# MoE expert outputs: compact row layout in DRAM, prefix sums of expert counts, and indirect stores issued from GpSimd

A Trainium2 kernel in raw Bass, reviewed for correctness before it was run.

## The reference

~~~python
import jax, jax.numpy as jnp
from jax import lax
import numpy as np
D_MODEL = 1024
BATCH = 1
SEQ = 512
DEPTH = 1
GRID_W = 64
MLA_HEADS = 8
MLA_NOPE = 64
MLA_ROPE = 32
MLA_V = 64
MLA_QK = MLA_NOPE + MLA_ROPE
Q_LORA = 256
KV_LORA = 128
MLA_WIDTH = MLA_HEADS * MLA_V
ROPE_THETA = 10000.0
Q_BLOCK = 128
NA_HEADS = 8
NA_DH = 64
NA_WIDTH = NA_HEADS * NA_DH
NA_KR_MAX = 8
NA_KC = 16
MIX_WIDTH = MLA_WIDTH + NA_WIDTH
OFF_CQ = 0
OFF_CKV = OFF_CQ + Q_LORA
OFF_KPE = OFF_CKV + KV_LORA
OFF_NA = OFF_KPE + MLA_ROPE
IN_COLS = OFF_NA + 3 * NA_WIDTH
N_GROUPS = 4
EXPERTS_PER_GROUP = 4
N_EXPERTS = N_GROUPS * EXPERTS_PER_GROUP
TOP_K_IN_GROUP = 2
D_EXPERT = 256
EPS = 1e-6
kernel_name = 'hybrid_mla_natten_hiermoe_encoder'
def rms_norm(x, g):
    xf = x.astype(jnp.float32)
    y = xf * lax.rsqrt(jnp.mean(xf * xf, axis=-1, keepdims=True) + EPS)
    return (y * g.astype(jnp.float32)).astype(x.dtype)
def rope_2d_tables(seq):
    t = jnp.arange(seq)
    row = (t // GRID_W).astype(jnp.float32)
    col = (t % GRID_W).astype(jnp.float32)
    n_freq = MLA_ROPE // 4
    inv = ROPE_THETA ** (-jnp.arange(n_freq, dtype=jnp.float32) / n_freq)
    ang_r = row[:, None] * inv[None, :]
    ang_c = col[:, None] * inv[None, :]
    return (jnp.cos(ang_r), jnp.sin(ang_r), jnp.cos(ang_c), jnp.sin(ang_c))
def _rotate(x, cos, sin):
    x1, x2 = jnp.split(x, 2, axis=-1)
    return jnp.concatenate([x1 * cos - x2 * sin, x2 * cos + x1 * sin], axis=-1)
def apply_rope_2d(x, tabs):
    cos_r, sin_r, cos_c, sin_c = [t.astype(x.dtype) for t in tabs]
    xr, xc = jnp.split(x, 2, axis=-1)
    return jnp.concatenate([_rotate(xr, cos_r, sin_r), _rotate(xc, cos_c, sin_c)], axis=-1)
def mla_mix(c_q, c_kv, k_pe, g_q_a, w_q_b, g_kv_a, w_kv_b, g_q, g_k, tabs):
    B, S, _ = c_q.shape
    q = (rms_norm(c_q, g_q_a) @ w_q_b).reshape(B, S, MLA_HEADS, MLA_QK)
    kv = (rms_norm(c_kv, g_kv_a) @ w_kv_b).reshape(B, S, MLA_HEADS, MLA_NOPE + MLA_V)
    q_nope, q_pe = q[..., :MLA_NOPE], q[..., MLA_NOPE:]
    k_nope, v = kv[..., :MLA_NOPE], kv[..., MLA_NOPE:]
    scale = MLA_QK ** -0.5
    q_nope = rms_norm(q_nope, g_q[:MLA_NOPE]) * scale
    q_pe = apply_rope_2d(rms_norm(q_pe, g_q[MLA_NOPE:]), [t[:, None, :] for t in tabs]) * scale
    k_nope = rms_norm(k_nope, g_k[:MLA_NOPE])
    k_pe = apply_rope_2d(rms_norm(k_pe, g_k[MLA_NOPE:]), tabs)
    nb = S // Q_BLOCK
    qn_b = q_nope.reshape(B, nb, Q_BLOCK, MLA_HEADS, MLA_NOPE).transpose(1, 0, 2, 3, 4)
    qp_b = q_pe.reshape(B, nb, Q_BLOCK, MLA_HEADS, MLA_ROPE).transpose(1, 0, 2, 3, 4)
    def attend(blk):
        qn, qp = blk
        s = (jnp.einsum('bqhd,bkhd->bhqk', qn, k_nope)
             + jnp.einsum('bqhr,bkr->bhqk', qp, k_pe)).astype(jnp.float32)
        p = jax.nn.softmax(s, axis=-1).astype(v.dtype)
        return jnp.einsum('bhqk,bkhd->bqhd', p, v)
    o = lax.map(attend, (qn_b, qp_b))
    return o.transpose(1, 0, 2, 3, 4).reshape(B, S, MLA_WIDTH)
def na_mix(q, k, v, g_q, g_k, rpb):
    B, S, H, dh = q.shape
    rows = S // GRID_W
    kr = min(NA_KR_MAX, rows)
    q = rms_norm(q, g_q) * (dh ** -0.5)
    k = rms_norm(k, g_k)
    qg = q.reshape(B, rows, GRID_W, H, dh).transpose(1, 0, 2, 3, 4)
    kg = k.reshape(B, rows, GRID_W, H, dh)
    vg = v.reshape(B, rows, GRID_W, H, dh)
    cols = jnp.arange(GRID_W)
    cs = jnp.clip(cols - NA_KC // 2, 0, GRID_W - NA_KC)
    col_mask = (cols[None, :] >= cs[:, None]) & (cols[None, :] < cs[:, None] + NA_KC)
    dc = jnp.clip(cols[None, :] - cols[:, None], -(NA_KC - 1), NA_KC - 1) + NA_KC - 1
    rpb_c = rpb[:, :, dc]
    neg = jnp.finfo(jnp.float32).min
    def attend_row(args):
        r, q_row = args
        rs = jnp.clip(r - kr // 2, 0, rows - kr)
        k_band = lax.dynamic_slice_in_dim(kg, rs, kr, axis=1)
        v_band = lax.dynamic_slice_in_dim(vg, rs, kr, axis=1)
        dr = rs + jnp.arange(kr) - r + NA_KR_MAX - 1
        bias = jnp.take(rpb_c, dr, axis=1).transpose(0, 2, 1, 3)
        s = jnp.einsum('bchd,bijhd->bhcij', q_row, k_band).astype(jnp.float32)
        s = jnp.where(col_mask[:, None, :], s + bias.astype(jnp.float32)[None], neg)
        p = jax.nn.softmax(s.reshape(B, H, GRID_W, kr * GRID_W), axis=-1)
        p = p.reshape(B, H, GRID_W, kr, GRID_W).astype(v.dtype)
        return jnp.einsum('bhcij,bijhd->bchd', p, v_band)
    o = lax.map(attend_row, (jnp.arange(rows), qg))
    return o.transpose(1, 0, 2, 3, 4).reshape(B, S, H * dh)
def hier_moe(h, w_rg, b_rg, w_re, b_re, w_gate, w_up, w_down):
    B, S, _ = h.shape
    hf = h.astype(jnp.float32)
    p_g = jax.nn.softmax(hf @ w_rg.astype(jnp.float32) + b_rg.astype(jnp.float32), axis=-1)
    pg_top, g_idx = lax.top_k(p_g, 1)
    le = (hf @ w_re.astype(jnp.float32) + b_re.astype(jnp.float32)).reshape(
        B, S, N_GROUPS, EXPERTS_PER_GROUP)
    g_onehot = jax.nn.one_hot(g_idx[..., 0], N_GROUPS, dtype=jnp.float32)
    le_sel = jnp.sum(le * g_onehot[..., None], axis=2)
    p_e = jax.nn.softmax(le_sel, axis=-1)
    pe_top, e_idx = lax.top_k(p_e, TOP_K_IN_GROUP)
    wts = pg_top * pe_top / jnp.sum(pe_top, axis=-1, keepdims=True)
    eid = g_idx * EXPERTS_PER_GROUP + e_idx
    combine = jnp.sum(jax.nn.one_hot(eid, N_EXPERTS, dtype=jnp.float32) * wts[..., None], axis=-2)
    a = jnp.einsum('bsd,edf->bsef', h, w_gate)
    u = jnp.einsum('bsd,edf->bsef', h, w_up)
    hid = jax.nn.silu(a) * u * combine[..., None].astype(h.dtype)
    return jnp.einsum('bsef,efd->bsd', hid, w_down)
def setup_inputs(seed: int = 0) -> dict:
    key = jax.random.key(seed)
    ks = jax.random.split(key, 24)
    L, D = DEPTH, D_MODEL
    f32 = jnp.float32
    def nrm(k, shape, scale):
        return jax.random.normal(k, shape, f32) * scale
    def gain(k, shape):
        return 1.0 + 0.05 * jax.random.normal(k, shape, f32)
    return {
        'x': jax.random.normal(ks[0], (BATCH, SEQ, D), f32),
        'g_mix_norm': gain(ks[1], (L, D)),
        'w_in': nrm(ks[2], (L, D, IN_COLS), D ** -0.5),
        'g_q_a': gain(ks[3], (L, Q_LORA)),
        'w_q_b': nrm(ks[4], (L, Q_LORA, MLA_HEADS * MLA_QK), Q_LORA ** -0.5),
        'g_kv_a': gain(ks[5], (L, KV_LORA)),
        'w_kv_b': nrm(ks[6], (L, KV_LORA, MLA_HEADS * (MLA_NOPE + MLA_V)), KV_LORA ** -0.5),
        'g_mla_q': gain(ks[7], (L, MLA_QK)),
        'g_mla_k': gain(ks[8], (L, MLA_QK)),
        'g_na_q': gain(ks[9], (L, NA_DH)),
        'g_na_k': gain(ks[10], (L, NA_DH)),
        'na_rpb': nrm(ks[11], (L, NA_HEADS, 2 * NA_KR_MAX - 1, 2 * NA_KC - 1), 0.1),
        'g_mla_out': gain(ks[12], (L, MLA_WIDTH)),
        'g_na_out': gain(ks[13], (L, NA_WIDTH)),
        'w_out': nrm(ks[14], (L, MIX_WIDTH, D), MIX_WIDTH ** -0.5),
        'g_ffn_norm': gain(ks[15], (L, D)),
        'w_router_group': nrm(ks[16], (L, D, N_GROUPS), D ** -0.5),
        'b_router_group': nrm(ks[17], (L, N_GROUPS), 0.01),
        'w_router_expert': nrm(ks[18], (L, D, N_EXPERTS), D ** -0.5),
        'b_router_expert': nrm(ks[19], (L, N_EXPERTS), 0.01),
        'w_gate': nrm(ks[20], (L, N_EXPERTS, D, D_EXPERT), D ** -0.5),
        'w_up': nrm(ks[21], (L, N_EXPERTS, D, D_EXPERT), D ** -0.5),
        'w_down': nrm(ks[22], (L, N_EXPERTS, D_EXPERT, D), D_EXPERT ** -0.5),
    }
def reference(x, g_mix_norm, w_in, g_q_a, w_q_b, g_kv_a, w_kv_b, g_mla_q, g_mla_k,
              g_na_q, g_na_k, na_rpb, g_mla_out, g_na_out, w_out, g_ffn_norm,
              w_router_group, b_router_group, w_router_expert, b_router_expert,
              w_gate, w_up, w_down):
    B, S, _ = x.shape
    tabs = rope_2d_tables(S)
    for l in range(DEPTH):
        h = rms_norm(x, g_mix_norm[l])
        proj = h @ w_in[l]
        c_q = proj[..., OFF_CQ:OFF_CKV]
        c_kv = proj[..., OFF_CKV:OFF_KPE]
        k_pe = proj[..., OFF_KPE:OFF_NA]
        na = proj[..., OFF_NA:].reshape(B, S, 3, NA_HEADS, NA_DH)
        o_a = mla_mix(c_q, c_kv, k_pe, g_q_a[l], w_q_b[l], g_kv_a[l], w_kv_b[l],
                      g_mla_q[l], g_mla_k[l], tabs)
        o_b = na_mix(na[:, :, 0], na[:, :, 1], na[:, :, 2], g_na_q[l], g_na_k[l], na_rpb[l])
        mixed = jnp.concatenate([rms_norm(o_a, g_mla_out[l]), rms_norm(o_b, g_na_out[l])], axis=-1)
        x = x + mixed @ w_out[l]
        h2 = rms_norm(x, g_ffn_norm[l])
        x = x + hier_moe(h2, w_router_group[l], b_router_group[l], w_router_expert[l],
                         b_router_expert[l], w_gate[l], w_up[l], w_down[l])
    return x
_drawn_inputs = setup_inputs
def setup_inputs(seed=0):
    import zlib
    import numpy as np
    out = dict(_drawn_inputs(seed))
    spreads = {}
    factors = {'b_router_group': 16.044, 'b_router_expert': 8.0}
    for name, (base, spread) in spreads.items():
        noise = np.random.default_rng([zlib.crc32(name.encode()), seed]).standard_normal(out[name].shape)
        drawn = base * np.exp(spread * noise) if base else spread * noise
        out[name] = __import__('jax').numpy.asarray(drawn.astype(out[name].dtype))
    for name, factor in factors.items():
        out[name] = (out[name] * factor).astype(out[name].dtype)
    return out
~~~

## The kernel before

This version passed the check below.

Parts that the change does not touch are left out, as marked.

~~~python
import math
import numpy as np
import concourse.bass as bass
from concourse import mybir
from contextlib import ExitStack
P = 128
SEQ, D_MODEL = 512, 1024
T = SEQ // P
KD = D_MODEL // P
GRID_W = 64
ROWS = SEQ // GRID_W
TCOLS = GRID_W // T
ROPE_BASE = 10000.0
H = 8
NOPE, ROPE, DV = 64, 32, 64
QK = NOPE + ROPE
Q_LORA, KV_LORA = 256, 128
LAT = Q_LORA + KV_LORA + ROPE
DH = 64
NAW = H * DH
IN_COLS = LAT + 3 * NAW
KR_MAX, KC = 8, 16
RPB_R, RPB_C = 2 * KR_MAX - 1, 2 * KC - 1
RPB_N = H * RPB_R * RPB_C
RPB_PAD = 8
RB_RUN = (ROWS - 1) * RPB_C + 2 * KC
HALF = P // 2
WIN = [(max(P * t - HALF, 0), min(P * t + P + HALF, SEQ)) for t in range(T)]
G, EPG = 4, 4
E = G * EPG
F = 256
EPS = 1e-6
NEG = -1.0e30
C_MIX, C_LAT, C_OUT, C_FFN = 0, 8, 11, 19
C_QG, C_KG, C_NQ, C_NK = 27, 28, 29, 30
C_FFN2 = 31
NCOL = 39
R_QPE, R_KPE, R_INVN, R_INVQ, R_BIAS = 0, 32, 64, 67, 70
NROW = R_BIAS + G + E
CAP = SEQ
K_TRI, K_ONE, K_CNT, K_E, K_BASE, K_DIG = 0, P, 2 * P, 3 * P, 3 * P + E, 3 * P + 2 * E
NK = K_DIG + 3 * T
PASSES = SEQ // P
FAR = 1 << 20
TOP = 2
def build(nc, x, cols_d, rows_d, rope_d, ident_d, rpb_d, consts_d, w_in, w_qb, w_kvb, w_out, w_r,
          w_gate, w_up, w_down, out):
    fp32 = mybir.dt.float32
    ALU = mybir.AluOpType
    ACT = mybir.ActivationFunctionType
    bf16 = mybir.dt.bfloat16
    i32, u32 = mybir.dt.int32, mybir.dt.uint32
    AX = mybir.AxisListType
    ctx = ExitStack()
    with ctx:
        def sem(name):
            return ctx.enter_context(nc.semaphore(name))
        KB = 256
        arena = ctx.enter_context(nc.sbuf_tensor("arena", [P, 204 * KB], fp32))
        small = ctx.enter_context(nc.sbuf_tensor("small", [P, 980], fp32))
# ... lines 61 to 96 left out
        PT = [at(199, 4, P), at(201, 4, P)]
# ... lines 98 to 119 left out
        pos = [0]
        def sm(*shape):
            n = math.prod(shape)
            a = small[:, pos[0]:pos[0] + n]
# ... lines 124 to 133 left out
        ms_lat = sm(T, 3)
        rs_lat = sm(T, 3)
        ms_na = sm(2, T, H)
        rs_na = sm(2, T, H)
        ms_qk = sm(T, 3, H)
        rs_qk = sm(T, 3, H)
        mhalf = sm(32)
        kpr = sm(T, ROPE)
        rope_tmp = at(60, H * ROPE)
        kpe_tmp = sm(ROPE)
        logits = sm(T, E)
        wts = sm(T, TOP)
        slots = sm(T, TOP).bitcast(i32)
        most = sm(1)
        most_i = sm(1).bitcast(i32)
        tok_i = sm(E).bitcast(i32)
        tok_f = sm(2, E)
        digits = sm(3 * T // 2).bitcast(bf16)
        nmax = sm(2, H)
        ssum = sm(2, 2, H)
        rsum = sm(2, 2, H)
        ms_x1 = sm(T)
        rs_x1 = sm(T)
        ms_o = sm(2, 2)
        rs_o = sm(2, 2)
        bank = [ctx.enter_context(nc.psum_tensor(f"bank{i}", [P, 512], fp32)) for i in range(8)]
        TPB = [bank[0], bank[1]]
        MMB = bank[2:6]
        SB = [bank[2], bank[3]]
        OB = [bank[4], bank[5]]
        GU = [bank[2], bank[3]]
        YR = [[bank[4], bank[5]], [bank[6], bank[7]]]
        YB = [bank[6], bank[7]]
# ... lines 167 to 182 left out
        s_PTr, s_pv = sem("probsT_ready"), [sem("even_pv_done"), sem("odd_pv_done")]
        s_PT = [sem("even_probsT_ready"), sem("odd_probsT_ready")]
        s_oe, s_osq, s_on = sem("attn_out_read"), sem("attn_out_squared"), sem("attn_out_normed")
        s_mixT, s_y, s_x1 = sem("mixT_ready"), sem("y_ready"), sem("x1_ready")
        s_x1sq, s_h2s, s_h2T, s_lg, s_lgr = (sem("x1_squared"), sem("h2_ready"), sem("h2T_ready"),
                                             sem("logits_ready"), sem("logits_read"))
        s_var, s_root = sem("variance_ready"), sem("root_ready")
        s_k, s_h2st, s_digits = sem("constants_in"), sem("h2_stored"), sem("digits_ready")
        s_pick, s_exps, s_sel = sem("tops_ready"), sem("top_exps_ready"), sem("choice_ready")
        s_rank, s_counted, s_most = sem("ranks_ready"), sem("experts_counted"), sem("most_ready")
        s_pass = [sem(f"dve_chain_pass{j}") for j in range(PASSES)]
        s_cnt, s_hot, s_ix, s_tok = sem("counts_ready"), sem("onehots_ready"), sem("indices_ready"), sem("tokens_ready")
        s_clear = sem("gather_buffers_cleared")
        s_wgu = [sem("even_w_gate_up_in"), sem("odd_w_gate_up_in")]
        s_wdn = [sem("even_w_down_in"), sem("odd_w_down_in")]
        s_xg = [sem("even_rows_gathered"), sem("odd_rows_gathered")]
        s_tt, s_te = sem("expert_transposed"), sem("expert_transposes_read")
        s_gu, s_sil, s_hid = sem("gate_up_ready"), sem("silu_ready"), sem("hidden_ready")
        s_dn, s_ya, s_yv = sem("down_ready"), sem("y_left_copied"), sem("y_right_copied")
        s_yst = [sem("even_y_stored"), sem("odd_y_stored")]
        s_back, s_fin = [sem("even_y_back"), sem("odd_y_back")], sem("result_ready")
        c_act, c_dve, c_pool = sem("act_chain"), sem("dve_chain"), sem("pool_chain")
        order = [("x", t, b) for t in range(T) for b in range(2)]
        order += [("lat", t, 0) for t in range(T)]
        order += [(w, t, 0) for t in range(T) for w in ("nak", "naq")]
# ... lines 208 to 215 left out
        def bank_read(p):
            kind, t, h = order[p]
            if kind in ("nap", "p"):
                u = (T * H if kind == "p" else 0) + t * H + h
                return s_PT[u % 2], u // 2 + 1
            return s_tpe[p % 2], sum(k[0] not in ("nap", "p") for k in order[p % 2:p + 1:2])
        roots = [("x", t) for t in range(T)] + [("lat", 0), ("nak", 0), ("naq", 0)]
        roots += [("qk", t) for t in range(T)] + [(w, t) for t in range(T) for w in ("out", "x1")]
        root = {key: n for n, key in enumerate(roots)}
        def mme_after(i):
            t, j = divmod(i - 4 * T, 4)
            return i + 1 if i < 4 * T else 4 * T + 6 * t + (1, 2, 4, 6)[j]
        h2_dram = nc.dram_tensor("h2_rows", (SEQ, D_MODEL), fp32, kind="Internal").ap()
        y_dram = nc.dram_tensor("expert_rows", (E * CAP, D_MODEL), fp32, kind="Internal").ap()
        def turn_x(g, b):
            return 3 * g - 1 + b if not (isinstance(g, int) and g % E == 0) else 3 * g + b
        def turn_h(g):
            return 3 * g + 4 if not (isinstance(g, int) and g % E == E - 1) else 3 * g + 2
        def passes(eng, run):
            run(0)
            eng.wait_ge(s_most, 1)
            fullest = eng.value_load(most_i[0:1, 0:1], min_val=0, max_val=SEQ)
            for j in range(1, PASSES):
                with eng.If(fullest > j * P):
                    run(j)
        def experts(eng, step):
# ... lines 242 to 254 left out
        def y_stored(eng, j, e, par, half):
            if not isinstance(e, int) or E * j + e >= 2:
                eng.wait_ge(s_yst[par], 16 * (half + E // 2 * j))
        block = ctx.enter_context(nc.Block())
        def rotate(eng, link, v, c, s, tmp, n):
# ... lines 260 to 272 left out
        def _(sp):
            for t in range(T):
                sp.dma_start(x_sb[:, t, :], x[t]).then_inc(s_x[t], 16)
            win = w_in.rearrange("(k p) n -> p k n", p=P)
            sp.dma_start(w_lat, win[:, :, 0:LAT]).then_inc(s_win[0], 16)
            base = RPB_PAD + (RPB_R // 2) * RPB_C + (KC // 2 - 1)
            first = RPB_N + 2 * RPB_PAD - base - RB_RUN
            for h in range(H):
                src = bass.AP(tensor=rpb_d.tensor, offset=first - h * RPB_R * RPB_C,
                              ap=[[1, TCOLS], [RPB_C, ROWS], [1, RB_RUN]])
                sp.dma_start(rb[:, h, 0:RB_RUN], src).then_inc(s_rb, 16)
            sp.dma_start(w_k, win[:, :, LAT + NAW:LAT + 2 * NAW]).then_inc(s_win[1], 16)
            sp.dma_start(w_q, win[:, :, LAT:LAT + NAW]).then_inc(s_win[2], 16)
            sp.dma_start(w_v, win[:, :, LAT + 2 * NAW:IN_COLS]).then_inc(s_win[3], 16)
            sp.dma_start(wqb_sb, w_qb.rearrange("(k p) n -> p k n", p=P)).then_inc(s_wqb, 16)
            sp.dma_start(wkvb_sb, w_kvb).then_inc(s_wkvb, 16)
            sp.wait_ge(s_mm, 3 * T)
            sp.dma_start(w_o, w_out.rearrange("(k p) n -> p k n", p=P)).then_inc(s_wo, 16)
            sp.wait_ge(s_oe, T)
            sp.dma_start(w_r_sb, w_r).then_inc(s_wr, 16)
            sp.dma_start(konst, consts_d).then_inc(s_k, 16)
            def load_gu(e, par):
                for i, w in enumerate((w_gate, w_up)):
# ... lines 296 to 300 left out
            def row(w, e):
                return w[e:e + 1] if isinstance(e, int) else w[bass.ds(e, 1)]
            sp.wait_ge(s_tp, turn["q", T - 1, 1] + 1)
            load_gu(0, 0)
            load_dn(0, 0)
            load_gu(1, 1)
            load_dn(1, 1)
            for t in range(T):
                sp.wait_ge(s_h2s, t + 1)
                sp.dma_start(h2_dram[t * P:(t + 1) * P, :], h2s).then_inc(s_h2st, 16)
            def pass_sp(j):
                if j > 0:
                    sp.wait_ge(s_dn, 2 * E * j)
                    for par in range(2):
                        load_gu(par, par)
                        load_dn(par, par)
                def step(e, par, half):
                    g = E * j + e
                    if not final(e, 2):
                        sp.wait_ge(s_gu, g + 1)
                        load_gu(e + 2, par)
                        sp.wait_ge(s_dn, 2 * g + 2)
                        load_dn(e + 2, par)
                    sp.wait_ge(s_ya, g + 1)
                    sp.wait_ge(s_yv, g + 1)
                    sp.dma_start(y_rows(e, j), y_sb[par]).then_inc(s_yst[par], 16)
                experts(sp, step)
            def y_rows(e, j):
                if isinstance(e, int):
                    return y_dram[e * CAP + j * P:e * CAP + (j + 1) * P, :]
                return y_dram[bass.ds(e * CAP + j * P, P), :]
            passes(sp, pass_sp)
            for t in range(T):
                sp.wait_ge(s_fin, t + 1)
                sp.dma_start(out[t], x_sb[:, t, :]).then_inc(s_out, 16)
            sp.wait_ge(s_out, 16 * T)
        @block.gpsimd
        def _(pool):
            n = [0]
            def link(ins):
                n[0] += 1
                ins.then_inc(c_pool, 1)
                pool.wait_ge(c_pool, n[0])
            def inverse_root(key, v, n):
                pool.wait_ge(s_var, root[key] + 1)
                nc.gpsimd.tensor_tensor(v, v, mhalf[:, 0:n], ALU.pow).then_inc(s_root, 1)
            link(nc.gpsimd.memset(mhalf, -0.5))
            for t in range(T):
                inverse_root(("x", t), rs_x[:, t:t + 1], 1)
            pool.wait_ge(s_rb, 16 * H)
            for kind, off in ((0, HALF // ROWS), (1, 0), (2, 0)):
                nj = bm_n[kind] // ROWS
# ... lines 353 to 367 left out
            def square(i, src, width, evacs):
                pool.wait_ge(s_mme, evacs)
                if i >= 2:
                    pool.wait_ge(s_sqf, i - 1)
                nc.gpsimd.tensor_tensor(sq[i % 2][:, 0:width], src, src, ALU.mult).then_inc(s_sqr, 1)
            def flat(v):
                return v.rearrange("p a b -> p (a b)")
            def rotate_q(t):
                pool.wait_ge(s_qn, t + 1)
                rotate(nc.gpsimd, link, q_sb[:, t, :, NOPE:QK].rearrange("p h (a b c) -> p h a b c", a=2, b=2),
                       rope_cos[:, t], rope_sin[:, t], rope_tmp, H)
# ... lines 379 to 387 left out
            inverse_root(("naq", 0), flat(rs_na[:, 1]), T * H)
            pool.wait_ge(s_rope, 32)
            for t in range(T):
                square(3 * T + 2 * t, q_sb[:, t, :, :].rearrange("p h d -> p (h d)"), H * QK, 4 * T + 6 * t + 2)
                pool.wait_ge(s_mme, 4 * T + 6 * t + 6)
                pool.wait_ge(s_sqf, 3 * T + 2 * t)
                nc.gpsimd.tensor_tensor(sq[1][:, 0:512].rearrange("p (h d) -> p h d", h=H),
                                        k_sb[:, t, :, 0:NOPE], k_sb[:, t, :, 0:NOPE],
                                        ALU.mult).then_inc(s_sqr, 1)
                inverse_root(("qk", t), flat(rs_qk[:, t]), 3 * H)
                if t > 0:
                    rotate_q(t - 1)
            rotate_q(T - 1)
            for t in range(T):
                inverse_root(("out", t), rs_o[:, t % 2], 2)
                inverse_root(("x1", t), rs_x1[:, t:t + 1], 1)
            pool.wait_ge(s_tp, turn["p", T - 1, H - 1] + 1)
            for b in xg:
                last = nc.gpsimd.memset(b, 0.0)
            link(last)
            pool.wait_ge(s_h2st, 16 * T)
            def pass_pool(j):
                pool.wait_ge(s_tok, j + 1)
                for e in range(E):
                    g = E * j + e
                    if g >= 2:
                        pool.wait_ge(s_tt, turn_x(g - 2, 1) + 1)
                    nc.gpsimd.indirect_dma_start(
                        out=xg[e % 2], out_offset=None, in_=h2_dram,
                        in_offset=bass.IndirectOffsetOnAxis(ap=tok_i[:, e:e + 1], axis=0),
                        bounds_check=SEQ - 1, oob_is_err=False).then_inc(s_xg[e % 2], 16)
                for par in range(2):
                    pool.wait_ge(s_yst[par], 16 * (E // 2) * (j + 1))
            passes(pool, pass_pool)
            for t in range(T):
                if t >= 2:
                    pool.wait_ge(s_fin, t - 1)
                for k in range(TOP):
                    nc.gpsimd.indirect_dma_start(
                        out=y_back[t % 2][k], out_offset=None, in_=y_dram,
                        in_offset=bass.IndirectOffsetOnAxis(ap=slots[:, t, k:k + 1], axis=0),
                        bounds_check=E * CAP - 1, oob_is_err=False).then_inc(s_back[t % 2], 16)
        @block.scalar
        def _(act):
            act.dma_start(ident, ident_d).then_inc(s_id, 16)
            act.dma_start(cols, cols_d).then_inc(s_cols, 16)
            act.dma_start(rows, rows_d.to_broadcast([P, NROW])).then_inc(s_rows, 16)
            act.dma_start(rope_cos, rope_d[0]).then_inc(s_rope, 16)
            act.dma_start(rope_sin, rope_d[1]).then_inc(s_rope, 16)
            n = [0]
            def link(ins):
                n[0] += 1
                ins.then_inc(c_act, 1)
                act.wait_ge(c_act, n[0])
# ... lines 442 to 447 left out
            def x1_squares(t):
                act.wait_ge(s_x1, 2 * t + 2)
                act.wait_ge(s_osq, t + 1)
                nc.scalar.activation(junk, x_sb[:, t, :], ACT.Square, scale=D_MODEL ** -0.5,
                                     accum_out=ms_x1[:, t:t + 1]).then_inc(s_x1sq, 1)
            for t in range(T):
                act.wait_ge(s_x[t], 16)
                nc.scalar.activation(xs[:, t, :], x_sb[:, t, :], ACT.Square, scale=D_MODEL ** -0.5,
                                     accum_out=ms_x[:, t:t + 1]).then_inc(s_sqx, 1)
            i = 0
            for dst, width in ((lat, LAT), (nak, NAW), (naq, NAW), (nav, NAW)):
# ... lines 459 to 477 left out
            for t in range(T):
                for w, (dst, col) in enumerate(((nakT, C_NK), (naqT, C_NQ))):
                    p = turn[("nak", "naq")[w], t, 0]
                    act.wait_ge(s_tp, p + 1)
                    nc.scalar.activation(dst[:, :, t * P:(t + 1) * P],
                                         TPB[p % 2][:, :].rearrange("p (a b) -> p a b", a=4), ACT.Copy,
                                         scale=cols[:, col:col + 1]).then_inc(s_tpe[p % 2], 1)
            for u in range(T * H):
                t, h = divmod(u, H)
# ... lines 487 to 495 left out
                nc.scalar.activation(Pb[u % 2][:, at0:at0 + hi - lo], s_bias[u % 2][:, 0:hi - lo], ACT.Exp,
                                     bias=nmax[:, u % 2, h:h + 1], scale=-1.0,
                                     accum_out=ssum[:, t % 2, 1, h:h + 1]).then_inc(s_ex, 1)
            for t in range(T):
                for w, (dst, col) in enumerate(((kT, C_KG), (qT, C_QG))):
                    for b in range(2):
                        p = turn[("k", "q")[w], t, b]
                        act.wait_ge(s_tp, p + 1)
                        nc.scalar.activation(dst[:, 4 * b:4 * b + 4, t * P:(t + 1) * P],
                                             TPB[p % 2][0:QK, :].rearrange("p (a b) -> p a b", a=4), ACT.Copy,
                                             scale=cols[0:QK, col:col + 1]).then_inc(s_tpe[p % 2], 1)
            for t in range(T):
                for h in range(H):
# ... lines 509 to 512 left out
                    nc.scalar.activation(Pb[u % 2], SB[u % 2][:, :], ACT.Exp, bias=nmax[:, u % 2, h:h + 1],
                                         accum_out=ssum[:, t % 2, 0, h:h + 1]).then_inc(s_ex, 1)
                    if h == 1 and t > 0:
                        out_squares(t - 1)
# ... lines 517 to 526 left out
            def pass_act(j):
                def left_y(e, par, half):
                    act.wait_ge(s_dn, 2 * (E * j + e) + 1)
                    y_stored(act, j, e, par, half)
                    nc.scalar.copy(y_sb[par][:, 0:512], YR[par][0][:, :]).then_inc(s_ya, 1)
                def step(e, par, half):
                    g = E * j + e
# ... lines 534 to 543 left out
        def _(dve):
# ... lines 545 to 556 left out
            def x_norm(t):
                dve.wait_ge(s_sqx, t + 1)
                wait_root(("x", t), nc.vector.tensor_scalar(rs_x[:, t:t + 1], ms_x[:, t:t + 1], EPS, None, ALU.add))
                nc.vector.tensor_scalar(xs[:, t, :], x_sb[:, t, :], rs_x[:, t:t + 1], None, ALU.mult).then_inc(s_xs, 1)
            def with_gain(dst, key, blocks, col):
                p = turn[key]
# ... lines 563 to 579 left out
            link(nc.vector.tensor_tensor(rs_lat, ms_lat, rows[:, R_INVN:R_INVN + 3].unsqueeze(1).to_broadcast([P, T, 3]),
                                         ALU.mult))
            wait_root(("lat", 0), nc.vector.tensor_scalar(rs_lat, rs_lat, EPS, None, ALU.add))
            for t in range(T):
                nc.vector.tensor_scalar(lat[:, t, 0:Q_LORA], lat[:, t, 0:Q_LORA], rs_lat[:, t, 0:1], None, ALU.mult)
                nc.vector.tensor_scalar(lat[:, t, Q_LORA:Q_LORA + KV_LORA], lat[:, t, Q_LORA:Q_LORA + KV_LORA],
                                        rs_lat[:, t, 1:2], None, ALU.mult).then_inc(s_latn, 1)
                link(nc.vector.scalar_tensor_tensor(kpr[:, t, :], lat[:, t, Q_LORA + KV_LORA:LAT], rs_lat[:, t, 2:3],
                                                    rows[:, R_KPE:R_KPE + ROPE], ALU.mult, ALU.mult))
# ... lines 589 to 592 left out
            def na_norm(w, buf):
                for t in range(T):
                    i = T + w * T + t
                    dve.wait_ge(s_sqr, i + 1)
                    nc.vector.tensor_reduce(ms_na[:, w, t, :], sq[i % 2][:, 0:NAW].rearrange("p (h d) -> p h d", h=H),
                                            AX.X, ALU.add).then_inc(s_sqf, 1)
                dve.wait_ge(s_sqf, 2 * T + w * T)
                wait_root((("nak", "naq")[w], 0),
# ... lines 601 to 609 left out
            for t in range(T):
# ... lines 611 to 613 left out
                nc.vector.tensor_reduce(ms_qk[:, t, 0, :], s3[:, :, 0:NOPE], AX.X, ALU.add)
                nc.vector.tensor_reduce(ms_qk[:, t, 1, :], s3[:, :, NOPE:QK], AX.X, ALU.add).then_inc(s_sqf, 1)
                dve.wait_ge(s_sqr, ik + 1)
                nc.vector.tensor_reduce(ms_qk[:, t, 2, :], sq[1][:, 0:512].rearrange("p (h d) -> p h d", h=H),
                                        AX.X, ALU.add).then_inc(s_sqf, 1)
                dve.wait_ge(s_sqf, ik + 1)
                link(nc.vector.tensor_tensor(rs_qk[:, t], ms_qk[:, t],
                                             rows[:, R_INVQ:R_INVQ + 3].unsqueeze(2).to_broadcast([P, 3, H]), ALU.mult))
                wait_root(("qk", t), nc.vector.tensor_scalar(rs_qk[:, t], rs_qk[:, t], EPS, None, ALU.add))
                pe_part = q_sb[:, t, :, NOPE:QK]
                link(nc.vector.tensor_tensor(pe_part, pe_part, rs_qk[:, t, 1, :].unsqueeze(2).to_broadcast([P, H, ROPE]),
# ... lines 625 to 649 left out
            def side(t, hh):
                if hh == 1:
                    dve.wait_ge(s_osq, t + 1)
                    wait_root(("out", t), nc.vector.tensor_scalar(rs_o[:, t % 2], ms_o[:, t % 2], EPS, None, ALU.add))
                    for half, o in enumerate((o_lat[t % 2], o_na[:, t, :])):
                        last = nc.vector.tensor_scalar(o, o, rs_o[:, t % 2, half:half + 1], None, ALU.mult)
# ... lines 656 to 659 left out
                if hh == 5:
                    for b in range(2):
                        dve.wait_ge(s_y, 2 * t + b + 1)
                        xh = x_sb[:, t, b * 512:(b + 1) * 512]
                        nc.vector.tensor_tensor(xh, xh, YB[b][:, :], ALU.add).then_inc(s_x1, 1)
                if hh == 6:
                    dve.wait_ge(s_x1sq, t + 1)
                    wait_root(("x1", t), nc.vector.tensor_scalar(rs_x1[:, t:t + 1], ms_x1[:, t:t + 1], EPS, None, ALU.add))
                    if t > 0:
                        dve.wait_ge(s_h2st, 16 * t)
                    nc.vector.tensor_scalar(h2s, x_sb[:, t, :], rs_x1[:, t:t + 1], None, ALU.mult).then_inc(s_h2s, 1)
                if hh == 7:
                    for b in range(2):
                        with_gain(h2T[:, 4 * b:4 * b + 4, :], ("h2", t, b), 4, C_FFN + 4 * b)
            def logits_out(t):
# ... lines 675 to 680 left out
                nc.vector.tensor_tensor(logits[:, t, :], YB[0][:, G:G + E], rows[:, R_BIAS + G:R_BIAS + G + E],
                                        ALU.add).then_inc(s_lgr, 1)
                dve.wait_ge(s_lgr, t + 1)
                link(nc.vector.max(gm, gp))
                link(nc.vector.max_index(gi.bitcast(u32), gm, gp))
                link(nc.vector.tensor_copy(gf, gi[:, 0:1].bitcast(u32)))
                link(nc.vector.tensor_scalar(oh, konst[:, K_E:K_E + G], gf, None, ALU.is_equal))
                link(nc.vector.tensor_tensor(prod.rearrange("p (g e) -> p g e", g=G),
                                             logits[:, t, :].rearrange("p (g e) -> p g e", g=G),
                                             oh.unsqueeze(2).to_broadcast([P, G, EPG]), ALU.mult))
                link(nc.vector.tensor_reduce(ep[:, 0:EPG], prod.rearrange("p (g e) -> p e g", g=G), AX.X, ALU.add))
                link(nc.vector.max(em, ep))
                link(nc.vector.max_index(ei.bitcast(u32), em, ep))
                nc.vector.tensor_scalar(r[:, 73:74], gm[:, 0:1], -1.0, None, ALU.mult)
                nc.vector.tensor_scalar(r[:, 75:76], em[:, 0:1], -1.0, None, ALU.mult).then_inc(s_pick, 1)
                link(nc.vector.tensor_copy(ef, ei[:, 0:2].bitcast(u32)))
                link(nc.vector.tensor_scalar(gf, gf, float(EPG), None, ALU.mult))
                link(nc.vector.tensor_scalar(ef, ef, gf, None, ALU.add))
                nc.vector.tensor_scalar(r[:, 80:96], konst[:, K_E:K_E + E], ef[:, 0:1], None, ALU.is_equal)
                link(nc.vector.tensor_scalar(r[:, 96:112], konst[:, K_E:K_E + E], ef[:, 1:2], None, ALU.is_equal))
                nc.vector.tensor_tensor(sels[:, t, 0:E], r[:, 80:96], r[:, 96:112], ALU.add).then_inc(s_sel, 1)
            def slots_out(t):
                r = route[:, t, :]
                dve.wait_ge(s_rank, t + 1)
                link(nc.vector.tensor_tensor(sels[:, t, 2 * E:3 * E], YB[1][:, 0:E], konst[:, K_BASE:K_BASE + E], ALU.add))
                for k in range(TOP):
                    link(nc.vector.tensor_tensor_reduce(out=r[:, 112:128], in0=r[:, 80 + 16 * k:96 + 16 * k],
                                                        in1=sels[:, t, 2 * E:3 * E], scale=1.0, scalar=0.0,
                                                        op0=ALU.mult, op1=ALU.add, accum_out=r[:, 78 + k:79 + k]))
                nc.vector.tensor_copy(slots[:, t, :], r[:, 78:80])
                nc.vector.scalar_tensor_tensor(sels[:, t, E:2 * E], YB[1][:, 0:E], 1.0, sels[:, t, 0:E],
                                               ALU.add, ALU.mult).then_inc(s_cnt, 1)
                dve.wait_ge(s_cnt, t + 1)
                onehot(t)
            def onehot(t):
                nc.vector.tensor_tensor(hot[t], konst[:, K_CNT:K_CNT + P].unsqueeze(1).to_broadcast([P, E, P]),
                                        sels[:, t, E:2 * E].unsqueeze(2).to_broadcast([P, E, P]),
                                        ALU.is_equal).then_inc(s_hot, 1)
            def weights_out(t):
                r = route[:, t, :]
                dve.wait_ge(s_exps, t + 1)
                link(nc.vector.tensor_scalar(r[:, 76:77], r[:, 74:75], 1.0, None, ALU.add))
                link(nc.vector.tensor_tensor(r[:, 77:78], r[:, 76:77], r[:, 72:73], ALU.mult))
                link(nc.vector.reciprocal(wts[:, t, 0:1], r[:, 77:78]))
                link(nc.vector.tensor_tensor(wts[:, t, 1:2], wts[:, t, 0:1], r[:, 74:75], ALU.mult))
            dve.wait_ge(s_bm, 1)
            for u in range(T * H + 1):
                if u < T * H:
# ... lines 729 to 734 left out
                    nc.vector.tensor_tensor_reduce(out=s_bias[u % 2][:, 0:hi - lo], in0=SB[u % 2][:, 0:hi - lo],
                                                   in1=bm[kind][:, h, :], scale=-1.0, scalar=3.0e38,
                                                   op0=ALU.add, op1=ALU.min,
                                                   accum_out=nmax[:, u % 2, h:h + 1]).then_inc(s_mx, 1)
                if u > 0:
                    tt, hh = divmod(u - 1, H)
# ... lines 741 to 744 left out
            dve.wait_ge(s_k, 16)
            nc.vector.tensor_copy(digits, konst[:, K_DIG:K_DIG + 3 * T]).then_inc(s_digits, 1)
            for u in range(T * H + 1):
                if u < T * H:
                    t, h = divmod(u, H)
                    dve.wait_ge(s_S, T * H + u + 1)
                    if u >= 2:
                        dve.wait_ge(s_ex, T * H + u - 1)
                    nc.vector.tensor_reduce(nmax[:, u % 2, h:h + 1], SB[u % 2][:, :], AX.X, ALU.max,
                                            negate=True).then_inc(s_mx, 1)
                if u > 0:
                    tt, hh = divmod(u - 1, H)
                    if hh == 0 and tt > 0:
                        attn_out(tt - 1, 0, (T + tt) * H)
                    probs_out(("p", tt, hh), T * H + u - 1, 4)
                    if tt > 0:
                        side(tt - 1, hh)
                    if tt > 1 and hh == 0:
                        logits_out(tt - 2)
                    if tt > 1 and hh == 3:
                        slots_out(tt - 2)
            attn_out(T - 1, 0, 2 * T * H)
            logits_out(T - 2)
            for hh in range(H):
                side(T - 1, hh)
                if hh == 3:
                    slots_out(T - 2)
            logits_out(T - 1)
            slots_out(T - 1)
            dve.wait_ge(s_counted, 1)
            link(nc.vector.tensor_reduce(most, YB[0][:, 64:64 + E], AX.X, ALU.max))
            nc.vector.tensor_copy(most_i, most).then_inc(s_most, 1)
            def pass_dve(j):
                if j > 0:
                    for t in range(T):
                        v = sels[:, t, E:2 * E]
                        link_in_pass(j, nc.vector.tensor_scalar(v, v, -float(P), None, ALU.add))
                        onehot(t)
                dve.wait_ge(s_ix, j + 1)
                ix = GU[1][:, 0:3 * E].rearrange("p (e c) -> p e c", c=3)
                link_in_pass(j, nc.vector.tensor_scalar(tok_f[:, 0, :], ix[:, :, 2], -float(FAR), float(FAR),
                                                        ALU.mult, ALU.add))
                link_in_pass(j, nc.vector.scalar_tensor_tensor(tok_f[:, 1, :], ix[:, :, 1], float(P), tok_f[:, 0, :],
                                                               ALU.mult, ALU.add))
                nc.vector.tensor_tensor(tok_i, tok_f[:, 1, :], ix[:, :, 0], ALU.add).then_inc(s_tok, 1)
                def read_x(e, par):
                    g = E * j + e
                    for b in range(2):
                        dve.wait_ge(s_tt, turn_x(g, b) + 1)
                        if b == 0 and (not isinstance(g, int) or g >= 2):
                            dve.wait_ge(s_gu, g - 1)
                        nc.vector.tensor_tensor(xT[par][:, 4 * b:4 * b + 4, :],
                                                x_bank(e, par, b)[:, :].rearrange("p (a b) -> p a b", a=4),
                                                cols[:, C_FFN2 + 4 * b:C_FFN2 + 4 * b + 4].unsqueeze(2)
                                                .to_broadcast([P, 4, P]), ALU.mult).then_inc(s_te, 1)
                def right_y(e, par, half):
                    dve.wait_ge(s_dn, 2 * (E * j + e) + 2)
                    y_stored(dve, j, e, par, half)
                    nc.vector.tensor_copy(y_sb[par][:, 512:1024], YR[par][1][:, :]).then_inc(s_yv, 1)
                def step(e, par, half):
                    g = E * j + e
# ... lines 806 to 820 left out
                right_y(E - 1, 1, E // 2 - 1)
            def link_in_pass(j, ins):
                m[j] += 1
                ins.then_inc(s_pass[j], 1)
# ... lines 825 to 829 left out
            for t in range(T):
                dve.wait_ge(s_back[t % 2], 32 * (t // 2 + 1))
                for k in range(TOP):
                    ins = nc.vector.scalar_tensor_tensor(x_sb[:, t, :], y_back[t % 2][k], wts[:, t, k:k + 1],
# ... lines 834 to 838 left out
        def _(pe):
# ... lines 840 to 1015 left out
            def pass_pe(j):
# ... lines 1017 to 1036 left out
                def down(e, par, half):
# ... lines 1038 to 1040 left out
                    if not isinstance(g, int) or g >= 2:
                        pe.wait_ge(s_ya, g - 1)
                        pe.wait_ge(s_yv, g - 1)
                    for b in range(2):
                        for k in range(2):
# ... lines 1046 to 1075 left out
def kernel(**inputs):
# ... lines 1077 to 1091 left out
    rows = np.concatenate([
        a["g_mla_q"][0][NOPE:], a["g_mla_k"][0][NOPE:],
        np.array([1 / Q_LORA, 1 / KV_LORA, 1 / ROPE, 1 / NOPE, 1 / ROPE, 1 / NOPE], f32),
        a["b_router_group"][0], a["b_router_expert"][0]]).reshape(1, NROW)
    def tiled(v):
        return np.ascontiguousarray(v.reshape(ROWS, T, TCOLS, -1).transpose(1, 2, 0, 3).reshape(T, P, -1))
    inv = ROPE_BASE ** (-np.arange(ROPE // 4, dtype=f32) / (ROPE // 4))
    tok = np.arange(SEQ)
    ang = np.stack([(tok // GRID_W)[:, None] * inv, (tok % GRID_W)[:, None] * inv], axis=1)
    cos = np.stack([np.cos(ang), np.cos(ang)], axis=2).reshape(SEQ, ROPE)
    sin = np.stack([-np.sin(ang), np.sin(ang)], axis=2).reshape(SEQ, ROPE)
    rope = np.stack([tiled(cos.astype(f32)), tiled(sin.astype(f32))]).transpose(0, 2, 1, 3)
    p = np.arange(P, dtype=f32)
    konst = np.concatenate([
        np.triu(np.ones((P, P), f32), 1), np.ones((P, P), f32), np.tile(p + 1, (P, 1)),
        np.tile(p[:E], (P, 1)), np.tile(CAP * p[:E], (P, 1)),
        np.stack([np.stack([p, np.full(P, t, f32), one], axis=1) for t in range(T)], axis=1).reshape(P, 3 * T)], axis=1)
    arrays = {
        "x": tiled(a["x"][0]), "cols": cols, "rows": rows, "rope": rope, "ident": np.eye(P, dtype=f32),
        "rpb": np.pad(a["na_rpb"].reshape(-1), RPB_PAD)[::-1], "consts": konst, "w_in": a["w_in"][0], "w_qb": a["w_q_b"][0],
        "w_kvb": a["w_kv_b"][0], "w_out": a["w_out"][0],
        "w_r": np.concatenate([a["w_router_group"][0], a["w_router_expert"][0]], axis=1)
        .reshape(KD, P, G + E).transpose(1, 0, 2),
        "w_gate": a["w_gate"][0], "w_up": a["w_up"][0], "w_down": a["w_down"][0],
    }
    arrays = {"in_" + k: np.ascontiguousarray(v) for k, v in arrays.items()}
    nc = bacc.Bacc("TRN2", target_bir_lowering=False, num_devices=1)
    args = [nc.dram_tensor(k, v.shape, mybir.dt.float32, kind="ExternalInput").ap() for k, v in arrays.items()]
    out = nc.dram_tensor("out", (T, P, D_MODEL), mybir.dt.float32, kind="ExternalOutput").ap()
# ... lines 1121 to 1125 left out
~~~

## The change

The expert outputs used to go to a DRAM buffer with a fixed capacity of 512 rows per expert. This version packs them into exactly 1024 rows, one per token and choice, by starting each expert at the exclusive prefix sum of the expert counts. The Vector engine derives token slots and per-pass destination rows from those starts. GpSimd then scatters only the valid rows of each 128-row block by indirect DMA and lets the bounds check drop the padding rows.

~~~diff
--- before.py
+++ after.py
@@ -36,10 +36,9 @@
 C_FFN2 = 31
 NCOL = 39
 R_QPE, R_KPE, R_INVN, R_INVQ, R_BIAS = 0, 32, 64, 67, 70
 NROW = R_BIAS + G + E
-CAP = SEQ
-K_TRI, K_ONE, K_CNT, K_E, K_BASE, K_DIG = 0, P, 2 * P, 3 * P, 3 * P + E, 3 * P + 2 * E
+K_TRI, K_ONE, K_CNT, K_E, K_DIG = 0, P, 2 * P, 3 * P, 3 * P + E
 NK = K_DIG + 3 * T
 PASSES = SEQ // P
 FAR = 1 << 20
 TOP = 2
@@ -146,9 +145,12 @@
         slots = sm(T, TOP).bitcast(i32)
         most = sm(1)
         most_i = sm(1).bitcast(i32)
         tok_i = sm(E).bitcast(i32)
+        row_i = sm(E).bitcast(i32)
         tok_f = sm(2, E)
+        counts = sm(E)
+        starts = sm(2, E)
         digits = sm(3 * T // 2).bitcast(bf16)
         nmax = sm(2, H)
         ssum = sm(2, 2, H)
         rsum = sm(2, 2, H)
@@ -191,9 +193,9 @@
         s_pick, s_exps, s_sel = sem("tops_ready"), sem("top_exps_ready"), sem("choice_ready")
         s_rank, s_counted, s_most = sem("ranks_ready"), sem("experts_counted"), sem("most_ready")
         s_pass = [sem(f"dve_chain_pass{j}") for j in range(PASSES)]
         s_cnt, s_hot, s_ix, s_tok = sem("counts_ready"), sem("onehots_ready"), sem("indices_ready"), sem("tokens_ready")
-        s_clear = sem("gather_buffers_cleared")
+        s_row = sem("rows_ready")
         s_wgu = [sem("even_w_gate_up_in"), sem("odd_w_gate_up_in")]
         s_wdn = [sem("even_w_down_in"), sem("odd_w_down_in")]
         s_xg = [sem("even_rows_gathered"), sem("odd_rows_gathered")]
         s_tt, s_te = sem("expert_transposed"), sem("expert_transposes_read")
@@ -225,9 +227,9 @@
         def mme_after(i):
             t, j = divmod(i - 4 * T, 4)
             return i + 1 if i < 4 * T else 4 * T + 6 * t + (1, 2, 4, 6)[j]
         h2_dram = nc.dram_tensor("h2_rows", (SEQ, D_MODEL), fp32, kind="Internal").ap()
-        y_dram = nc.dram_tensor("expert_rows", (E * CAP, D_MODEL), fp32, kind="Internal").ap()
+        y_dram = nc.dram_tensor("expert_rows", (TOP * SEQ, D_MODEL), fp32, kind="Internal").ap()
         def turn_x(g, b):
             return 3 * g - 1 + b if not (isinstance(g, int) and g % E == 0) else 3 * g + b
         def turn_h(g):
             return 3 * g + 4 if not (isinstance(g, int) and g % E == E - 1) else 3 * g + 2
@@ -320,16 +322,9 @@
                         sp.wait_ge(s_gu, g + 1)
                         load_gu(e + 2, par)
                         sp.wait_ge(s_dn, 2 * g + 2)
                         load_dn(e + 2, par)
-                    sp.wait_ge(s_ya, g + 1)
-                    sp.wait_ge(s_yv, g + 1)
-                    sp.dma_start(y_rows(e, j), y_sb[par]).then_inc(s_yst[par], 16)
                 experts(sp, step)
-            def y_rows(e, j):
-                if isinstance(e, int):
-                    return y_dram[e * CAP + j * P:e * CAP + (j + 1) * P, :]
-                return y_dram[bass.ds(e * CAP + j * P, P), :]
             passes(sp, pass_sp)
             for t in range(T):
                 sp.wait_ge(s_fin, t + 1)
                 sp.dma_start(out[t], x_sb[:, t, :]).then_inc(s_out, 16)
@@ -406,8 +401,17 @@
                 last = nc.gpsimd.memset(b, 0.0)
             link(last)
             pool.wait_ge(s_h2st, 16 * T)
             def pass_pool(j):
+                def scatter(e):
+                    if e == 0:
+                        pool.wait_ge(s_row, j + 1)
+                    pool.wait_ge(s_ya, E * j + e + 1)
+                    pool.wait_ge(s_yv, E * j + e + 1)
+                    nc.gpsimd.indirect_dma_start(
+                        out=y_dram, out_offset=bass.IndirectOffsetOnAxis(ap=row_i[:, e:e + 1], axis=0),
+                        in_=y_sb[e % 2], in_offset=None,
+                        bounds_check=TOP * SEQ - 1, oob_is_err=False).then_inc(s_yst[e % 2], 16)
                 pool.wait_ge(s_tok, j + 1)
                 for e in range(E):
                     g = E * j + e
                     if g >= 2:
@@ -415,8 +419,12 @@
                     nc.gpsimd.indirect_dma_start(
                         out=xg[e % 2], out_offset=None, in_=h2_dram,
                         in_offset=bass.IndirectOffsetOnAxis(ap=tok_i[:, e:e + 1], axis=0),
                         bounds_check=SEQ - 1, oob_is_err=False).then_inc(s_xg[e % 2], 16)
+                    if e >= 2:
+                        scatter(e - 2)
+                scatter(E - 2)
+                scatter(E - 1)
                 for par in range(2):
                     pool.wait_ge(s_yst[par], 16 * (E // 2) * (j + 1))
             passes(pool, pass_pool)
             for t in range(T):
@@ -425,9 +433,9 @@
                 for k in range(TOP):
                     nc.gpsimd.indirect_dma_start(
                         out=y_back[t % 2][k], out_offset=None, in_=y_dram,
                         in_offset=bass.IndirectOffsetOnAxis(ap=slots[:, t, k:k + 1], axis=0),
-                        bounds_check=E * CAP - 1, oob_is_err=False).then_inc(s_back[t % 2], 16)
+                        bounds_check=TOP * SEQ - 1, oob_is_err=False).then_inc(s_back[t % 2], 16)
         @block.scalar
         def _(act):
             act.dma_start(ident, ident_d).then_inc(s_id, 16)
             act.dma_start(cols, cols_d).then_inc(s_cols, 16)
@@ -698,17 +706,11 @@
                 link(nc.vector.tensor_scalar(ef, ef, gf, None, ALU.add))
                 nc.vector.tensor_scalar(r[:, 80:96], konst[:, K_E:K_E + E], ef[:, 0:1], None, ALU.is_equal)
                 link(nc.vector.tensor_scalar(r[:, 96:112], konst[:, K_E:K_E + E], ef[:, 1:2], None, ALU.is_equal))
                 nc.vector.tensor_tensor(sels[:, t, 0:E], r[:, 80:96], r[:, 96:112], ALU.add).then_inc(s_sel, 1)
-            def slots_out(t):
-                r = route[:, t, :]
+            def ranks_out(t):
                 dve.wait_ge(s_rank, t + 1)
-                link(nc.vector.tensor_tensor(sels[:, t, 2 * E:3 * E], YB[1][:, 0:E], konst[:, K_BASE:K_BASE + E], ALU.add))
-                for k in range(TOP):
-                    link(nc.vector.tensor_tensor_reduce(out=r[:, 112:128], in0=r[:, 80 + 16 * k:96 + 16 * k],
-                                                        in1=sels[:, t, 2 * E:3 * E], scale=1.0, scalar=0.0,
-                                                        op0=ALU.mult, op1=ALU.add, accum_out=r[:, 78 + k:79 + k]))
-                nc.vector.tensor_copy(slots[:, t, :], r[:, 78:80])
+                nc.vector.tensor_copy(sels[:, t, 2 * E:3 * E], YB[1][:, 0:E])
                 nc.vector.scalar_tensor_tensor(sels[:, t, E:2 * E], YB[1][:, 0:E], 1.0, sels[:, t, 0:E],
                                                ALU.add, ALU.mult).then_inc(s_cnt, 1)
                 dve.wait_ge(s_cnt, t + 1)
                 onehot(t)
@@ -761,20 +763,38 @@
                         side(tt - 1, hh)
                     if tt > 1 and hh == 0:
                         logits_out(tt - 2)
                     if tt > 1 and hh == 3:
-                        slots_out(tt - 2)
+                        ranks_out(tt - 2)
             attn_out(T - 1, 0, 2 * T * H)
             logits_out(T - 2)
             for hh in range(H):
                 side(T - 1, hh)
                 if hh == 3:
-                    slots_out(T - 2)
+                    ranks_out(T - 2)
             logits_out(T - 1)
-            slots_out(T - 1)
+            ranks_out(T - 1)
             dve.wait_ge(s_counted, 1)
-            link(nc.vector.tensor_reduce(most, YB[0][:, 64:64 + E], AX.X, ALU.max))
+            link(nc.vector.tensor_copy(counts, YB[0][:, 64:64 + E]))
+            link(nc.vector.tensor_reduce(most, counts, AX.X, ALU.max))
             nc.vector.tensor_copy(most_i, most).then_inc(s_most, 1)
+            def slots_out():
+                a, b = starts[:, 0, :], starts[:, 1, :]
+                link(nc.vector.memset(a[:, 0:1], 0.0))
+                link(nc.vector.tensor_copy(a[:, 1:E], counts[:, 0:E - 1]))
+                for shift in (1, 2, 4, 8):
+                    nc.vector.tensor_copy(b[:, 0:shift], a[:, 0:shift])
+                    link(nc.vector.tensor_tensor(b[:, shift:E], a[:, shift:E], a[:, 0:E - shift], ALU.add))
+                    a, b = b, a
+                for t in range(T):
+                    r = route[:, t, :]
+                    link(nc.vector.tensor_tensor(sels[:, t, 2 * E:3 * E], sels[:, t, 2 * E:3 * E], a, ALU.add))
+                    for k in range(TOP):
+                        link(nc.vector.tensor_tensor_reduce(out=r[:, 112:128], in0=r[:, 80 + 16 * k:96 + 16 * k],
+                                                            in1=sels[:, t, 2 * E:3 * E], scale=1.0, scalar=0.0,
+                                                            op0=ALU.mult, op1=ALU.add, accum_out=r[:, 78 + k:79 + k]))
+                    link(nc.vector.tensor_copy(slots[:, t, :], r[:, 78:80]))
+            slots_out()
             def pass_dve(j):
                 if j > 0:
                     for t in range(T):
                         v = sels[:, t, E:2 * E]
@@ -786,8 +806,16 @@
                                                         ALU.mult, ALU.add))
                 link_in_pass(j, nc.vector.scalar_tensor_tensor(tok_f[:, 1, :], ix[:, :, 1], float(P), tok_f[:, 0, :],
                                                                ALU.mult, ALU.add))
                 nc.vector.tensor_tensor(tok_i, tok_f[:, 1, :], ix[:, :, 0], ALU.add).then_inc(s_tok, 1)
+                dve.wait_ge(s_tok, j + 1)
+                p_col = konst[:, K_DIG:K_DIG + 1]
+                link_in_pass(j, nc.vector.tensor_scalar(tok_f[:, 0, :], counts, p_col, float(P * j), ALU.subtract, ALU.is_gt))
+                link_in_pass(j, nc.vector.tensor_scalar(tok_f[:, 0, :], tok_f[:, 0, :], -float(FAR), float(FAR),
+                                                        ALU.mult, ALU.add))
+                link_in_pass(j, nc.vector.tensor_scalar(tok_f[:, 1, :], starts[:, 0, :], p_col, float(P * j),
+                                                        ALU.add, ALU.add))
+                nc.vector.tensor_tensor(row_i, tok_f[:, 0, :], tok_f[:, 1, :], ALU.add).then_inc(s_row, 1)
                 def read_x(e, par):
                     g = E * j + e
                     for b in range(2):
                         dve.wait_ge(s_tt, turn_x(g, b) + 1)
@@ -1103,9 +1131,9 @@
     rope = np.stack([tiled(cos.astype(f32)), tiled(sin.astype(f32))]).transpose(0, 2, 1, 3)
     p = np.arange(P, dtype=f32)
     konst = np.concatenate([
         np.triu(np.ones((P, P), f32), 1), np.ones((P, P), f32), np.tile(p + 1, (P, 1)),
-        np.tile(p[:E], (P, 1)), np.tile(CAP * p[:E], (P, 1)),
+        np.tile(p[:E], (P, 1)),
         np.stack([np.stack([p, np.full(P, t, f32), one], axis=1) for t in range(T)], axis=1).reshape(P, 3 * T)], axis=1)
     arrays = {
         "x": tiled(a["x"][0]), "cols": cols, "rows": rows, "rope": rope, "ident": np.eye(P, dtype=f32),
         "rpb": np.pad(a["na_rpb"].reshape(-1), RPB_PAD)[::-1], "consts": konst, "w_in": a["w_in"][0], "w_qb": a["w_q_b"][0],
~~~

## The check

The check is the build for the chip, then a run in the instruction-level simulator with its race detector on. The run must end, and the outputs must be finite and agree with the reference within bounds. The ways it can end:

A. it passes
B. a data race: two accesses to the same memory (SBUF, PSUM or DRAM) that nothing orders, a PSUM bank conflict among them
C. a semaphore race: a wait that different increments can meet, or an increment or clear that is not ordered with a wait and can change what the wait sees
D. deadlock or hang: instructions wait on each other for ever, whether the build finds the cycle, the simulator stops, or the run times out
E. NaN or inf turns up in an output or on the way
F. wrong values: finite, but they differ from the reference by more than the check allows
G. a read of memory that was never written or still holds another tile's data, or an access out of bounds
H. the build refuses the kernel: no space, an operand or instruction that the hardware rules do not allow, or a check of the builder such as low-precision accumulation
I. the chip stops the program with an error

## The review, before the run

**Least trusted: reuse of `row_i` between passes.** `row_i` is a single buffer. DVE writes it in every pass with `nc.vector.tensor_tensor(row_i, ...).then_inc(s_row, 1)`. Pool's scatters read it as `row_i[:, e:e + 1]`. The forward edge is sound, because `pool.wait_ge(s_row, j + 1)` precedes scatter 0.

The backward edge is the doubtful one. In pass j, DVE waits for finished scatters only in `y_stored`, where `right_y(e)` waits for the store of e-2. The last, `right_y(15)`, therefore covers scatters 0 to 13. Scatters 14 and 15 are awaited only by Pool, in `pool.wait_ge(s_yst[par], 16 * (E // 2) * (j + 1))`.

DVE then enters pass j+1. It goes through `onehot`, `s_ix`, its own `s_tok` and `s_pass` links, and rewrites all 16 columns of `row_i`.
- `s_ix` comes from PE, which needs the one-hots and has no visible wait on the scatters.
- Pool's first gather of pass j+1 follows its `s_yst` wait, but it is released by `s_tok`, and DVE does not wait for that gather before writing `row_i`.
- The next DVE wait on `s_yst` is in `right_y(0)`, after the write.

So nothing visible orders the reads of columns 14 and 15 against the rewrite. `tok_i` has the same lifetime but is safe, since gather, `s_xg`, the PE transposes and DVE's reads form a chain. Several microseconds of one-hot work separate the two accesses, so values would probably survive. A detector that works on ordering would still object.

**Does pass 1 run?** It needs `fullest > 128`. The mean is 512·2/16 = 64. However, the attention outputs are averages over many keys and are then normalised, so tokens share a component. A rough estimate gives about 12% of the variance of h2, which shifts router logits by about 0.34 per column, with the scaled biases on top. The busiest group then takes about 39% of tokens, and its busiest expert about two thirds of those, near 134. A second pass is somewhat more likely than not.

**Concurrent scatters.** Scatters e and e+1 can be in flight together on `y_dram`. Their rows `starts + p + P*j` are disjoint and each index is unique within its DMA. This is safe unless the detector books the whole destination for an indirect store.

**Deadlock.** Pool issues gather(e), then scatter(e-2). `turn_x` and `turn_h` put X(e+1) before H(e), and evacuation lags one step (`right_y(E - 1, ...)` after the loop). Output e-2 therefore needs at most gather(e), already issued. Scatter(e-2) precedes gather(e+1), which only X(e+1) needs. No cycle found.

**Semaphores.** Each `s_yst[par]` gains 16 eight times per pass. Scatter e+2 waits `s_ya` and `s_yv`, whose producers waited for store e, so one sem never has two DMAs in flight. `s_row` rises once per pass.

**Prefix sum.** Input `[0, c0..c14]` with shifts 1, 2, 4, 8; four swaps return the result to `starts[:, 0, :]`, which pass code reads. The unlinked copy before a linked op follows the existing `r[:, 80:96]` pattern.

**Row values.** `(counts - p) > P*j` selects valid rows; the others add 2^20 and fail the bound 1023. All sums are exact in fp32. Counts total 1024, so every row is written before the gathers.

**Ordering of `slots`.** It is written and linked before DVE raises `s_tok`, which Pool awaits. `counts` is copied out before PE can reuse bank 6.

**Constants.** `K_DIG` column 0 is p, and `konst` must already live across passes for `K_CNT`.

**Space.** Visible `sm` calls total 768 floats before and 832 after. `cols`, `rows`, `ms_x` and `rs_x` would bring that to about 969 of 980. It is tight but probably fits.

**Operands.** A pointer scalar with an immediate in `tensor_scalar` looks ordinary. Stale `xg` rows are finite.

Chances: A 0.35, B 0.52, C 0.02, D 0.03, E 0.01, F 0.02, G 0.02, H 0.03, I 0.00.

Forecast: B.

## The result

The version failed with a data race.

~~~text
RaceCondition: Single-core race (core 0)
WRITE(small) without proper synchronization with prior op READ(small) that updates even_y_stored to 128, but this WRITE only waited on even_y_stored >= 112.
Prior Instruction I-742 :  PL DMACopy out=[dt.float32@expert_rows_set:[[1024, 1024], [1, 1024]]] in=[dt.float32@arena_set+9728:[[52224, 128], [1, 1024]], dt.int32@small_set+785:[[980, 128], [1, 1]], R[Pool_val_1023_740]] queue=qPoolDynamic mode=Copy oob_is_err=False cce_op=AluOpType.bypass single_packet=False ant_dge_precooked=False  update:S[even_y_stored]+=16
Current Instruction I-3085 : DVE TensorTensor wait:S[dve_chain_pass1]>=9 out=[dt.int32@small_set+771:[[980, 128], [1, 16]]] in=[dt.float32@small_set+787:[[980, 128], [1, 16]], dt.float32@small_set+803:[[980, 128], [1, 16]]] op=AluOpType.add  update:S[rows_ready]++1
~~~

## The repair

A later version passed the same check. Against the failing version:

~~~diff
--- before.py
+++ after.py
@@ -808,18 +808,21 @@
                                                                ALU.mult, ALU.add))
                 nc.vector.tensor_tensor(tok_i, tok_f[:, 1, :], ix[:, :, 0], ALU.add).then_inc(s_tok, 1)
                 dve.wait_ge(s_tok, j + 1)
                 p_col = konst[:, K_DIG:K_DIG + 1]
                 link_in_pass(j, nc.vector.tensor_scalar(tok_f[:, 0, :], counts, p_col, float(P * j), ALU.subtract, ALU.is_gt))
                 link_in_pass(j, nc.vector.tensor_scalar(tok_f[:, 0, :], tok_f[:, 0, :], -float(FAR), float(FAR),
                                                         ALU.mult, ALU.add))
                 link_in_pass(j, nc.vector.tensor_scalar(tok_f[:, 1, :], starts[:, 0, :], p_col, float(P * j),
                                                         ALU.add, ALU.add))
+                for par in range(2):
+                    if j > 0:
+                        dve.wait_ge(s_yst[par], 16 * (E // 2) * j)
                 nc.vector.tensor_tensor(row_i, tok_f[:, 0, :], tok_f[:, 1, :], ALU.add).then_inc(s_row, 1)
                 def read_x(e, par):
                     g = E * j + e
                     for b in range(2):
                         dve.wait_ge(s_tt, turn_x(g, b) + 1)
                         if b == 0 and (not isinstance(g, int) or g >= 2):
                             dve.wait_ge(s_gu, g - 1)
                         nc.vector.tensor_tensor(xT[par][:, 4 * b:4 * b + 4, :],
                                                 x_bank(e, par, b)[:, :].rearrange("p (a b) -> p a b", a=4),
~~~

## Why

**The fault.** `row_i` is one set of 16 columns. DVE rewrites it in every pass, and Pool's scatters read it as `row_i[:, e:e + 1]`. The forward edge exists: DVE ends the write with `.then_inc(s_row, 1)`, and Pool does `pool.wait_ge(s_row, j + 1)` before scatter 0. The backward edge, from the last scatters of pass j to the rewrite in pass j+1, is missing on DVE.

The numbers in the message identify both sides.

- **The write.** Its output is `small_set+771`, 16 wide, so `row_i` is columns 771 to 786. It waits on `dve_chain_pass1` at 9. Pass 1 links four one-hot steps, two steps for `tok_i` and three for `row_i`, which makes 9. This is the `row_i` write of pass 1.
- **The read.** Its index is at `small_set+785`, which is column 14, so it is scatter 14. It is the eighth even scatter of pass 0 and brings `even_y_stored` to 8·16 = 128.

DVE's only earlier waits on `s_yst` are in `y_stored`, which waits for `16 * (half + E // 2 * j)`. In pass 0, `right_y(14)` has half 7 and waits for 7·16 = 112, which covers even scatters 0 to 12. That is the 112 of the message. `right_y(15)` likewise waits for 112 on the odd semaphore, covering 1 to 13.

Pool does wait for 128 at the end of the pass. However, its next signal to DVE runs through the gathers of pass 1, and DVE needs those only in `read_x`, after the write. DVE's own wait for 128 comes in `right_y(0)` of pass 1: 16·(0 + 8·1) = 128. It is the right value, placed after the write.

The earlier version had no such hazard. SP stored to addresses computed by `y_rows(e, j)`, so a store read no index from SBUF. The change made `s_yst` also mark the end of an index read, but DVE's waits on it still followed only the reuse of `y_sb`.

**The repair.** The added loop waits for `16 * (E // 2) * j` on both semaphores just before the write. In pass 1 that is 128 on each. The even wait removes the reported pair. The odd wait covers scatter 15, whose index is column 786 and which the message did not reach. `if j > 0` skips pass 0, which has no earlier readers.

This is a cure, because every read of the old indices is complete before the rewrite. It adds no cycle in the visible code: scatters 14 and 15 of pass j-1 need nothing from DVE beyond its work of pass j-1, which precedes the new wait, and `s_tok` is raised before the new wait. Nothing else in the repair changes.

**Not settled.** One run stopped at the first pair. It does not show whether the values came out wrong, nor when an indirect DMA reads its indices within its lifetime.

## On a chip

Nothing shown measures it, but by the code the order is missing on a chip too: if the index read of scatter 14 or 15 came after the rewrite, that expert's pass-0 rows would go to the destinations of pass 1 or be dropped by the bounds check. The work between the two may make this unlikely, yet the Trainium skill's "DMA: Bandwidth & Descriptors" says that descriptors of DMAs issued from GpSimd are generated in software on the Q7 cores and names the completion semaphore as the ordering an author has, so only luck of timing would protect the values.

## The review in hindsight

The review was right in both letter and place. The deciding step was to follow the single buffer backwards across the pass boundary and count DVE's last store wait: "The last, `right_y(15)`, therefore covers scatters 0 to 13." It then named the columns left open, 14 and 15, and noted that "The next DVE wait on `s_yst` is in `right_y(0)`, after the write." The tool reported column 14, with 112 against 128.

It also separated `row_i` from `tok_i`, whose rewrite is ordered through the gather, the transposes and DVE's own reads.

The least certain part was whether pass 1 runs at all. The estimate of about 134 tokens for the busiest expert rests on rough assumptions about shared variance and bias, and B was given 0.52. The message names an instruction of pass 1, so that hedge is answered. The remark that values would probably survive stays unproven. The concern that two scatters in flight might be booked as a conflict on `y_dram` did not materialise: the repaired version still issues the second without waiting for the first to complete, and it passed.

## What to carry to other kernels

When a store changes from a computed address to an indirect one, its index buffer becomes an operand to treat as in use until the DMA's completion semaphore reaches its full count. Look for the writer's wait on the last readers before the buffer is rewritten in the next trip; waits meant for a double-buffered data tile can lag by two steps and leave the last two readers uncovered. A wait on the issuing engine does not help a different engine unless a signal carries it across before the write.
